# Transformer layer: three-branch attention, gated convolution and routed experts

A Trainium2 kernel in Tile, and a series of changes to it. Each change is traced through the code, then its result is given.

The kernel normalises and transposes `x`, then `h_half` scales each half of it in place and splits it into the float16 pair `hi` and `lo`. `fetch` loads a block of `w_in` into `raw`, scales it on ACT and splits it into `wh` and `wl`, while `job` runs 2 halves of 8 contraction steps with three matmuls each on PE. The tags `wh` and `wl` have two slots and `raw` has three, so a new block waits until an earlier block's readers are done. Data dependencies and slot releases are turned into semaphore waits at the build; `chain` and `tc.issue_after` add order between instructions of one engine. Attention, convolution, the output projection, routing and the experts follow.

## The inputs

The reference program's inputs, by name, type and shape:

~~~text
x: float32 [1, 1024, 1024]
c: float32 [1, 1024]
w_ada: float32 [1, 1024, 6144]
b_ada: float32 [1, 6144]
norm1_w: float32 [1, 1024]
w_in: float32 [1, 1024, 2840]
q_norm_w: float32 [1, 64]
k_norm_w: float32 [1, 3, 64]
cmp_pos_k: float32 [1, 32, 64]
cmp_pos_v: float32 [1, 32, 64]
cmp_k_w1: float32 [1, 2048, 256]
cmp_k_w2: float32 [1, 256, 64]
cmp_v_w1: float32 [1, 2048, 256]
cmp_v_w2: float32 [1, 256, 64]
conv_w: float32 [1, 3, 512]
out_norm_w: float32 [1, 1024]
w_out: float32 [1, 1024, 1024]
rel_bias: float32 [32, 8]
norm2_w: float32 [1, 1024]
w_group: float32 [1, 1024, 8]
b_group: float32 [1, 8]
w_expert: float32 [1, 1024, 64]
b_expert: float32 [1, 64]
w1: float32 [1, 64, 1024, 512]
w3: float32 [1, 64, 1024, 512]
w2: float32 [1, 64, 512, 1024]
~~~

## The kernel

This version passes the check below. Parts that the changes do not touch are left out, as marked.

~~~python
import math
from contextlib import ExitStack
import numpy as np
import concourse.bass as bass
import concourse.tile as tile
from concourse import mybir
F32 = mybir.dt.float32
F32R = mybir.dt.float32r
BF = mybir.dt.bfloat16
F16 = mybir.dt.float16
I32 = mybir.dt.int32
U32 = mybir.dt.uint32
AF = mybir.ActivationFunctionType
ALU = mybir.AluOpType
AX = mybir.AxisListType
PSUM = bass.MemoryType.PSUM
DRAM = bass.MemoryType.DRAM
S = 1024
D = 1024
KT = D // 128
NT = S // 128
HEADS = 8
HD = 64
NCB = 63
NE = 64
FE = 512
EPS = 1e-6
NEG = -60000.0
MFLOOR = -30000.0
WS = 64.0
FILL = (2.75, 0.8)
RING = 8
ADA = 5
XB = 6
MERGE_LAG = 6
LOGS = math.log(1024.0)
CAP = 64
GCAP = 256
VOFF = 1023
VLEN = 2048
RLEN = 384
NREL = VLEN + RLEN
BIG = 1.0e6
N_IN = 2840
# ... lines 45 to 57 left out
def view(ap, off, dims):
    return bass.AP(tensor=ap.tensor, offset=ap.offset + off, ap=[ap.ap[0]] + [list(d) for d in dims])
def tile_layer(tc, A, out, dbg=None):
    nc = tc.nc
    dbg = dbg or {}
    est = ExitStack()
    V, ACT, PE, POOL, SP = nc.vector, nc.scalar, nc.tensor, nc.gpsimd, nc.sync
    const = est.enter_context(tc.tile_pool(name="const", bufs=1))
    dram = est.enter_context(tc.tile_pool(name="scratch", bufs=1, space=DRAM))
    psum_p = tc.tile_pool(name="psum", bufs=2, space=PSUM)
    cur = {"pool": psum_p.__enter__(), "one": None}
    def ps(tag="mx"):
        if cur["one"]:
            return cur["pool"].tile([128, 512], F32, name="ps", tag="ps", bufs=4)
        return cur["pool"].tile([128, 512], F32, name=tag, tag=tag, bufs=2)
    def dump(name, ap):
        if name in dbg:
            SP.dma_start(dbg[name], ap)
    jp = const.tile([128, 128], F32, name="jp")
    POOL.iota(jp, pattern=[[1, 128]], base=0, channel_multiplier=-1, allow_small_or_imprecise_dtypes=True)
    identf = const.tile([128, 128], F32, name="identf")
    V.tensor_scalar(identf, jp, 0.0, None, op0=ALU.is_equal)
    identh = const.tile([128, 128], F16, name="identh")
    V.tensor_scalar(identh, jp, 0.0, None, op0=ALU.is_equal)
    jx = const.tile([128, 128], F32, name="jx")
    POOL.iota(jx, pattern=[[1, 128]], base=-127, channel_multiplier=1, allow_small_or_imprecise_dtypes=True)
    exch = const.tile([128, 128], F16, name="exch")
    V.tensor_scalar(exch, jx, 0.0, None, op0=ALU.is_equal)
    trib = const.tile([128, 128], BF, name="trib")
    V.tensor_scalar(trib, jp, 0.0, None, op0=ALU.is_gt)
    onesb = const.tile([128, 128], BF, name="onesb")
    V.memset(onesb, 1.0)
    ones = const.tile([128, 128], F32, name="ones")
    V.memset(ones, 1.0)
    blk = const.tile([128, 128], F32, name="blk")
# ... lines 93 to 95 left out
    io64 = const.tile([128, 64], F32, name="io64")
    POOL.iota(io64, pattern=[[1, 64]], base=0, channel_multiplier=0, allow_small_or_imprecise_dtypes=True)
    tokid = const.tile([128, NT], F32, name="tokid")
    POOL.iota(tokid, pattern=[[128, NT]], base=0, channel_multiplier=1, allow_small_or_imprecise_dtypes=True)
    epsc = const.tile([128, 1], F32, name="epsc")
    V.memset(epsc, EPS)
    mhalf = const.tile([128, 8], F32, name="mhalf")
    POOL.memset(mhalf, -0.5)
    edge_q = const.tile([128, 128], F16, name="edge_q")
    V.tensor_scalar(edge_q, jp, 0.0, NEG, op0=ALU.is_le, op1=ALU.mult)
    edge_k = const.tile([128, 128], F16, name="edge_k")
    V.tensor_scalar(edge_k, jp, 0.0, NEG, op0=ALU.is_ge, op1=ALU.mult)
    ccol = const.tile([128, KT], F32, name="ccol")
    ACT.dma_start(ccol, A["c"].rearrange("o (p j) -> p (o j)", j=KT))
    vecs = const.tile([39, 128], F32, name="vecs")
    for i, nm in enumerate(("norm1_w", "norm2_w", "out_norm_w")):
        POOL.dma_start(vecs[8 * i:8 * i + 8, :], A[nm].rearrange("o (k p) -> (o k) p", p=128))
    POOL.dma_start(vecs[24:36, :], A["conv_w"][0].rearrange("w (i p) -> (w i) p", p=128))
    for p0 in (0, 64):
        POOL.dma_start(vecs[36:37, p0:p0 + 64], A["q_norm_w"])
        POOL.dma_start(vecs[37:39, p0:p0 + 64], A["k_norm_w"][0, 1:3])
    pv = ps()
    PE.transpose(pv[:, 0:39], vecs, identf[0:39, 0:39])
    vcols = const.tile([128, 39], F32, name="vcols")
    V.tensor_copy(vcols, pv[:, 0:39])
    nwc = vcols[:, 36:39]
    V.tensor_scalar(nwc[:, 0:1], nwc[:, 0:1], HD ** -0.5 / WS, None, op0=ALU.mult)
    V.tensor_scalar(nwc[:, 1:3], nwc[:, 1:3], 1.0 / WS, None, op0=ALU.mult)
    knc = const.tile([128, 64], F32, name="knc")
    POOL.dma_start(knc, A["k_norm_w"][0, 0:1].to_broadcast([128, 64]))
    convw = vcols[:, 24:36].rearrange("p (w i) -> p i w", w=3)
    modc = const.tile([128, 48], F32, name="modc")
    a1 = const.tile([128, KT], F32, name="a1")
    a2 = const.tile([128, KT], F32, name="a2")
    sh2p = const.tile([128, KT], F32, name="sh2p")
    a2p = const.tile([128, KT], F32, name="a2p")
    n2p = const.tile([128, KT], F32, name="n2p")
    POOL.dma_start(n2p.rearrange("p (h k) -> p h k", h=2), A["norm2_w"][0].rearrange("(h p k) -> p h k", h=2, k=4))
    modD = dram.tile([3, 2, D], F32, name="modD")
    SH1, SC1, SH2, SC2 = (modc[:, 0:8], modc[:, 8:16], modc[:, 24:32], modc[:, 32:40])
    rs2 = const.tile([128, NT], F32, name="rs2")
    OF = const.tile([128, NT, NE], BF, name="OF")
    OI = const.tile([128, NT], I32, name="OI")
    relHD = dram.tile([2, 8, NREL], F16, name="relHD")
    nearKD = dram.tile([128, 2, HEADS * 256], F16, name="nearKD")
    nearQD = dram.tile([128, HEADS * 256], F16, name="nearQD")
    relb = const.tile([33, 8], F32, name="relb")
    V.memset(relb[32:33, :], NEG)
    POOL.dma_start(relb[0:32, :], A["rel_bias"])
    relh = const.tile([33, 2, 8], F16, name="relh")
    V.tensor_copy(relh[:, 0, :], relb)
    V.tensor_sub(relh[:, 1, :], relb, relh[:, 0, :])
    def rel_steps(pool):
        for c0 in range(0, NREL, 512):
            n = min(512, NREL - c0)
            oh = pool.tile([33, 512], F16, name="oh", tag="ada")
# ... lines 152 to 156 left out
            rhl = pool.tile([8, 2, 512], F16, name="rhl", tag="ada")
# ... lines 158 to 161 left out
        for i, dst, off in ((0, nearKD[:, 0, :], VOFF - 127), (1, nearKD[:, 1, :], VOFF - 127), (0, nearQD, VLEN)):
            nf = pool.tile([128, HEADS * 256], F16, name="nf", tag="ada")
# ... lines 164 to 167 left out
            nh = pool.tile([128, HEADS * 256], F16, name="nh", tag="ada")
            for c in range(4):
                cs = slice(c * 512, (c + 1) * 512)
                p = ps()
                PE.matmul(p, exch, nf[:, cs], start=True, stop=True)
                ACT.activation(nh[:, cs], p, AF.Copy)
                if c == 1:
                    yield
            POOL.dma_start(dst, nh)
            yield
    mix_p = tc.tile_pool(name="mix", bufs=1, side="right")
    mixp = mix_p.__enter__()
    ht_p = tc.tile_pool(name="hT", bufs=1, side="right")
    ht = ht_p.__enter__()
    hi = ht.tile([128, KT, S], F16, name="hi")
    lo = ht.tile([128, KT, S], F16, name="lo")
    win_p = tc.tile_pool(name="win", bufs=2, side="right")
    win = win_p.__enter__()
    ad_p = tc.tile_pool(name="ada1", bufs=2, side="right")
    ad = ad_p.__enter__()
    tmp_p = tc.tile_pool(name="tmp", bufs=1, side="right")
    tmp = tmp_p.__enter__()
    ACT.preload_act_table_set("natural_log_exp_and_others")
    csig = const.tile([128, KT], F32, name="csig")
    ACT.activation(csig, ccol, AF.Exp, scale=-1.0)
    V.tensor_scalar(csig, csig, 1.0, None, op0=ALU.add)
    V.reciprocal(csig, csig)
    V.tensor_mul(ccol, ccol, csig)
    scb = ad.tile([128, KT, 32], F32, name="scb", bufs=1)
    V.tensor_copy(scb, ccol[:, :, None].to_broadcast([128, KT, 32]))
    modrow = {}
    modr = ad.tile([128, 2, 512], F32, name="modr", bufs=1)
    wada = A["w_ada"][0].rearrange("(p j) n -> p j n", j=KT)
    def ada_first(pool):
        br = pool.tile([1, 2048], F32, name="brow", bufs=1)
        POOL.dma_start(br, A["b_ada"][:, 0:2048])
        ws = []
        for j in range(KT):
            w = pool.tile([128, 2048], F32, name="ada", tag="ada")
            SP.dma_start(w, wada[:, j, 0:2048])
            ws.append(w)
            yield
        p = ps("acc")
        for j in range(-1, KT):
            for h in range(2):
                for c in range(4):
                    o = h * 1024 + c * 256
                    l, r_ = (scb[:, j, :], ws[j][:, o:o + 256]) if j >= 0 else (ones[0:1, 0:32], br[:, o:o + 256])
                    PE.matmul(p[32 * c:32 * c + 32, h * 256:h * 256 + 256], l, r_,
                              start=(j < 0 and h == 0), stop=(j == KT - 1), skip_group_check=True)
        mr = modr[:, 0, :]
        ACT.activation(mr[:, 256:512], p[:, 256:512], AF.Copy)
        V.tensor_copy(mr[:, 0:256], p[:, 0:256])
        pt = ps()
        for t in range(4):
            PE.transpose(pt[:, t * 128:(t + 1) * 128], mr[:, t * 128:(t + 1) * 128], identf)
        V.tensor_copy(modc[:, 0:16].rearrange("p (h c t) -> p h c t", h=2, c=4),
                      pt.rearrange("p (h t c r) -> p h c t r", h=2, t=2, c=4)[:, :, :, :, 0])
        V.scalar_tensor_tensor(a1, SC1, 1.0, vcols[:, 0:8], op0=ALU.add, op1=ALU.mult)
        yield
    def ada_done(s, p):
        modrow[s] = modr[:, s % 2, :]
        ACT.activation(modrow[s], p, AF.Copy)
        POOL.dma_start(modD[s].rearrange("h (c j) -> c h j", c=4), modrow[s][0:128:32, :].rearrange("c (h j) -> c h j", h=2))
        yield
        pt = ps()
        for t in range(4):
            PE.transpose(pt[:, t * 128:(t + 1) * 128], modrow[s][:, t * 128:(t + 1) * 128], identf)
        V.tensor_copy(modc[:, s * 16:(s + 1) * 16].rearrange("p (h c t) -> p h c t", h=2, c=4),
                      pt.rearrange("p (h t c r) -> p h c t r", h=2, t=2, c=4)[:, :, :, :, 0])
    def ada_sums(s):
        p = ps("acc")
        for h in range(2):
            c0 = s * 2048 + h * 1024
            acc = tmp.tile([128, D], F32, name="acc", tag="yz"[h])
            for j in range(KT):
                w = ad.tile([128, D], F32, name="ada", tag="ada")
# ... lines 245 to 250 left out
            br = ad.tile([1, D], F32, name="brow", tag="ada")
            SP.dma_start(br, A["b_ada"][:, c0:c0 + 1024])
            yield
            for l, r in ((ones[0:1, 0:32], br), (ones[:, 0:32], acc)):
                for c in range(4):
                    PE.matmul(p[32 * c:32 * c + 32, h * 256:h * 256 + 256], l, r[:, c * 256:c * 256 + 256],
                              start=(h == 0 and r is br), stop=(r is acc), skip_group_check=True)
        yield from ada_done(s, p)
    def mod_bcast(dst, s, h):
        SP.dma_start(dst, modD[s, h:h + 1, :].to_broadcast([128, D]))
    def in_rows(dst, s, h):
        SP.dma_start(dst.rearrange("p (h k) -> p h k", h=2), modD[s, h].rearrange("(h p k) -> p h k", h=2, k=4))
# ... lines 263 to 267 left out
    ready, heads = {}, {}
    def fetch(idx):
        if idx >= len(blocks) or idx in ready:
            return
        c0 = blocks[idx]
        n = 24 if c0 == GATE0 else 128
        raw = win.tile([128, KT, n], F32, name="raw", tag="raw", bufs=3)
        SP.dma_start(raw, w_in[:, :, c0:c0 + n])
        wh = win.tile([128, KT, n], F16, name="wh", tag="wh")
        with tc.issue_after(heads[1]) if 2 <= idx <= 4 else ExitStack():
            ACT.activation(raw, raw, AF.Copy, scale=WS)
        ACT.activation(wh, raw, AF.Copy)
        wl = win.tile([128, KT, n], F16, name="wl", tag="wl")
        POOL.tensor_sub(wl, raw, wh)
        ready[idx] = (wh, wl)
    posts = []
    def advance():
        for g_ in list(posts):
            if next(g_, posts) is posts:
                posts.remove(g_)
    def job(idx, tags, post):
        fetch(idx)
        wh, wl = ready[idx]
        for b in range(2):
            p = ps(tags[b])
            for k in range(KT):
                m = slice(b * 512, (b + 1) * 512)
                PE.matmul(p, wh[:, k, :], hi[:, k, m], start=(k == 0), stop=False)
                PE.matmul(p, wh[:, k, :], lo[:, k, m], start=False, stop=False)
                PE.matmul(p, wl[:, k, :], hi[:, k, m], start=False, stop=(k == KT - 1))
                if k == 3:
                    if b == 0 and heads.get(1):
                        fetch(idx + 1)
                    advance()
                yield
            g_ = post(p, b)
            if next(g_, posts) is not posts:
                advance()
                posts.append(g_)
            else:
                advance()
    x_rows = A["x"][0]
    xTs = [[mixp.tile([128, 4, 512], F32, name="xT", tag=f"m{b}{i}") for i in range(2)] for b in range(2)]
    head_p = tc.tile_pool(name="head", bufs=1)
    hp = head_p.__enter__()
    ada0_p = tc.tile_pool(name="ada0", bufs=ADA)
    ap0 = ada0_p.__enter__()
    ssq = hp.tile([128, NT], F32, name="ssq")
    rs1 = hp.tile([128, NT], F32, name="rs1")
    def x_load(t):
        xt = hp.tile([128, D], F32, name="xt", bufs=XB)
        SP.dma_start(xt, x_rows[t * 128:(t + 1) * 128, :])
        return xt
    def x_tile(t, xt):
        junk = hp.tile([128, D], BF, name="junk")
        ACT.activation(junk, xt, AF.Square, accum_out=ssq[:, t:t + 1])
        V.tensor_scalar(rs1[:, t:t + 1], ssq[:, t:t + 1], 1.0 / D, EPS, op0=ALU.mult, op1=ALU.add)
        POOL.tensor_tensor(rs1[:, t:t + 1], rs1[:, t:t + 1], mhalf[:, 0:1], op=ALU.pow)
        V.tensor_scalar(xt, xt, rs1[:, t:t + 1], None, op0=ALU.mult)
        for k0 in (0, 4):
            p = ps(("pp", "st")[k0 // 4])
            for k in range(4):
                PE.transpose(p[:, k * 128:(k + 1) * 128], xt[:, (k0 + k) * 128:(k0 + k + 1) * 128], identf)
            dst = xTs[t // 4][k0 // 4][:, :, t % 4 * 128:(t % 4 + 1) * 128]
            src = p.rearrange("p (k n) -> p k n", k=4)
            if k0:
                ACT.activation(dst, src, AF.Copy)
            else:
                V.tensor_copy(dst, src)
    last_h = {}
    def chain(key, make):
        with tc.issue_after(last_h[key]) if key in last_h else ExitStack():
            i_ = make()
        last_h[key] = i_.ins
    def h_half(b):
        m = slice(b * 512, (b + 1) * 512)
        def scaled(k):
            if k < KT:
                xk = xTs[b][k // 4][:, k % 4, :]
                if k % 2:
                    chain("a", lambda: ACT.activation(xk, xk, AF.Identity, scale=a1[:, k:k + 1], bias=SH1[:, k:k + 1]))
                else:
                    chain("v", lambda: V.tensor_scalar(xk, xk, a1[:, k:k + 1], SH1[:, k:k + 1],
                                                       op0=ALU.mult, op1=ALU.add))
        scaled(0)
        for k in range(KT):
            xk = xTs[b][k // 4][:, k % 4, :]
            chain("a", lambda: ACT.activation(hi[:, k, m], xk, AF.Copy))
            heads[b] = last_h["a"]
            if k == 0:
                scaled(1)
            scaled(k + 2)
            chain("v", lambda: V.tensor_sub(lo[:, k, m], xk, hi[:, k, m]))
            yield
# ... lines 362 to 364 left out
    for j in range(KT):
        next(ada)
        if j in (2, 4):
            fetch(j // 2 - 1)
    next(ada)
    jobs = [job(i, ("pp", "st"), (lambda i: lambda p, b: cmp_post(i)(p, b))(i)) for i in range(2)]
    for _ in h_half(0):
        for steps in jobs:
            next(steps)
    for _ in h_half(1):
        pass
    fetch(2)
    ada0_p.__exit__(None, None, None)
    head_p.__exit__(None, None, None)
    def later_mod():
        yield from rel_steps(ad)
        yield from ada_sums(1)
        yield from ada_sums(2)
        yield
        V.scalar_tensor_tensor(a2, SC2, 1.0, vcols[:, 8:16], op0=ALU.add, op1=ALU.mult)
        in_rows(sh2p, 1, 1)
        in_rows(a2p, 2, 0)
        V.scalar_tensor_tensor(a2p, a2p, 1.0, n2p, op0=ALU.add, op1=ALU.mult)
    mod_steps = later_mod()
    MH = [mixp.tile([128, KT, 512], F16, name="MH", tag=f"m{b}0") for b in range(2)]
    ML = [mixp.tile([128, KT, 512], F16, name="ML", tag=f"m{b}1") for b in range(2)]
    qa = est.enter_context(tc.tile_pool(name="qa", bufs=1, reuse_waits="tile"))
    tab0 = qa.tile([128, 2, 8], F32, name="tab0")
    crow = qa.tile([128, 1, 8], F32, name="crow")
# ... lines 394 to 396 left out
    attn_p = tc.tile_pool(name="attn", bufs=1)
    at = attn_p.__enter__()
    KA = [at.tile([128, NT, 2, 128], F16, name=f"KA{g}") for g in range(2)]
    KB = [at.tile([128, NT, 2, 128], F16, name=f"KB{g}") for g in range(2)]
    KAc = [at.tile([128, 64], F16, name=f"KAc{g}") for g in range(2)]
    KBc = [at.tile([128, 64], F16, name=f"KBc{g}") for g in range(2)]
    VH = [at.tile([128, NT, 2, 65], F16, name=f"VH{b}") for b in range(2)]
    VL = [at.tile([128, NT, 2, 64], F16, name=f"VL{b}") for b in range(2)]
    VCH = [at.tile([63, 65], F16, name=f"VCH{g}") for g in range(2)]
    VCL = [at.tile([63, 64], F16, name=f"VCL{g}") for g in range(2)]
    QA = [(qa, at)[b].tile([128, HEADS, 512], F16, name=f"QA{b}", tag=f"q{b}") for b in range(2)]
    gates = at.tile([128, NT, 24], F32, name="gates")
    sel = at.tile([3, 3], F32, name="sel")
    V.tensor_scalar(sel, jp[0:3, 0:3], 0.0, None, op0=ALU.is_equal)
    def attn_constants():
        for b in range(2):
            V.memset(VH[b][:, :, :, 64:65], 1.0)
        for g in range(2):
            V.memset(VCH[g][:, 64:65], 1.0)
            V.memset(KB[g][64:128], 0.0)
            for b in range(2):
                V.tensor_copy(KB[g][64:67, :, b, :], sel[:, b:b + 1][:, :, None].to_broadcast([3, NT, 128]))
            V.memset(KBc[g][64:128, :], 0.0)
            V.tensor_copy(KBc[g][64:67, :], sel[:, 2:3].to_broadcast([3, 64]))
    cmp_p = tc.tile_pool(name="cmp", bufs=1)
    cp = cmp_p.__enter__()
    Sg = {}
    cmp_left = {0, 1}
    def cmp_post(kvi):
        pw, w1n, w2n = (("cmp_pos_k", "cmp_k_w1", "cmp_k_w2"), ("cmp_pos_v", "cmp_v_w1", "cmp_v_w2"))[kvi]
        def post(p, b):
            if b == 0:
                Sg[kvi] = [cp.tile([128, S], F32, name=f"S{g}") for g in range(2)]
            for g in range(2):
                src = p[g * 64:g * 64 + 64, :]
                V.tensor_scalar(Sg[kvi][g][0:64, b * 512:(b + 1) * 512], src, 1.0 / WS, None, op0=ALU.mult)
                if b == 0:
                    ACT.activation(Sg[kvi][g][64:128, 0:511], src[:, 1:512], AF.Copy, scale=1.0 / WS)
                else:
                    ACT.activation(Sg[kvi][g][64:128, 511:1023], src, AF.Copy, scale=1.0 / WS)
            if b == 0:
                return
            while kvi == 1 and 0 in cmp_left:
                yield
            posr = cp.tile([16, 128], F32, name="posr")
            POOL.dma_start(posr, A[pw][0].rearrange("(a r) d -> a (r d)", r=2))
            w2t = cp.tile([128, 2, 64], F32, name="w2t")
# ... lines 444 to 446 left out
            def w1_load(i):
                w1t = cp.tile([128, 4, 256], F32, name="w1t", bufs=3)
                POOL.dma_start(w1t, w1v[:, 4 * i:4 * i + 4, :])
                w1s.append(w1t)
# ... lines 451 to 455 left out
            pos2 = cp.tile([128, 16], F32, name="pos2")
            V.tensor_copy(pos2, pt[:, 0:16])
            Z = cp.tile([128, 16, 128], F32, name="Z")
            for g in range(2):
                V.memset(Z[:, :, g * 64 + 63:g * 64 + 64], 0.0)
                V.tensor_tensor(Z[:, :, g * 64:g * 64 + 63], view(Sg[kvi][g][:, :], 16 * 62, [[2, 16], [-16, 63]]),
                                pos2[:, :, None].to_broadcast([128, 16, 63]), op=ALU.add)
            yield
            yield
# ... lines 465 to 474 left out
            hid = cp.tile([128, 2, 128], F32, name="hid")
            for t in range(2):
                e = cp.tile([128, 128], F32, name="e")
                ACT.activation(e, ph[t], AF.Exp, scale=-1.0)
                V.tensor_scalar(e, e, 1.0, None, op0=ALU.add)
                V.reciprocal(e, e)
                V.tensor_mul(hid[:, t, :], ph[t], e)
            yield
            if kvi == 0:
# ... lines 484 to 486 left out
                sk = cp.tile([128, 2], F32, name="sk")
                jk = cp.tile([128, 64], F32, name="jk")
                ACT.activation(jk, pk[:, 0:64], AF.Square, accum_out=sk[:, 0:1])
                V.tensor_scalar(sk[:, 0:1], sk[:, 0:1], 1.0 / HD, EPS, op0=ALU.mult, op1=ALU.add)
                POOL.tensor_tensor(sk[:, 1:2], sk[:, 0:1], mhalf[:, 0:1], op=ALU.pow)
                V.scalar_tensor_tensor(jk, pk[:, 0:64], sk[:, 1:2], knc, op0=ALU.mult, op1=ALU.mult)
                yield
                pt = ps()
                PE.transpose(pt[0:64, 0:128], jk, identf)
                for g in range(2):
                    kf = cp.tile([64, 64], F32, name="kf")
# ... lines 498 to 512 left out
    def square(src, scale):
        sq = tmp.tile([128, 512], F32, name="sq", bufs=2)
        ACT.activation(sq, src, AF.Square, scale=scale)
        return sq
    def rstd_of(sq):
        m = ps()
        PE.matmul(m, blk, sq, start=True, stop=True)
        r = tmp.tile([128, 512], F32, name="r")
        ACT.activation(r, m, AF.Ln, bias=epsc)
        ACT.activation(r, r, AF.Exp, scale=-0.5)
        t = tmp.tile([128, 512], F32, name="t")
        ACT.activation(t, r, AF.Square)
        V.scalar_tensor_tensor(t, m, EPS, t, op0=ALU.add, op1=ALU.mult)
        V.tensor_scalar(t, t, -0.5, 1.5, op0=ALU.mult, op1=ALU.add)
        V.tensor_mul(r, r, t)
        return r
    def key_post(br):
        def post(p, b):
            sq = square(p, 1.0 / WS)
            yield
            r = rstd_of(sq)
            kn = tmp.tile([128, 512], F32, name="kn", tag="f", bufs=2)
            V.scalar_tensor_tensor(kn, p, nwc[:, 1 + br:2 + br], r, op0=ALU.mult, op1=ALU.mult)
            for g in range(2):
                gs = slice(g * 64, g * 64 + 64)
                src = kn[gs, :].rearrange("p (j n) -> p j n", j=4)
                js = slice(b * 4, b * 4 + 4)
                ACT.activation(KA[g][0:64, js, br, :], src, AF.Copy)
                ACT.activation(KA[g][64:128, js, br, :], src, AF.Copy)
                POOL.tensor_sub(KB[g][0:64, js, br, :], src, KA[g][gs, js, br, :])
        return post
    def value_post(br):
        def post(p, b):
            vt = tmp.tile([128, 512], F32, name="vt", tag="f", bufs=2)
            ACT.activation(vt, p, AF.Copy, scale=1.0 / WS)
            yield
            pt = ps()
            for j in range(4):
                PE.transpose(pt[:, j * 128:(j + 1) * 128], vt[:, j * 128:(j + 1) * 128], identf)
            src = pt.rearrange("p (j g d) -> p j g d", j=4, g=2)
            vh = VH[br][:, b * 4:b * 4 + 4, :, 0:64]
            ACT.activation(vh, src, AF.Copy)
            V.tensor_sub(VL[br][:, b * 4:b * 4 + 4], src, vh)
        return post
    def query_post(i):
        def post(p, b):
            sq = square(p, 1.0 / WS)
            yield
            r = rstd_of(sq)
            qf = tmp.tile([128, 512], F32, name="qf", tag="f", bufs=2)
            V.scalar_tensor_tensor(qf, p, nwc[:, 0:1], r, op0=ALU.mult, op1=ALU.mult)
            for o in range(2):
                a0, a1_ = 64 * o, 64 * o + 64
                dst = QA[b][:, 2 * i + o, :]
                ACT.activation(dst[a0:a1_], qf[a0:a1_], AF.Copy)
                POOL.tensor_sub(dst[64 - a0:128 - a0], qf[a0:a1_], dst[a0:a1_])
        return post
    def gate_job(idx):
        fetch(idx)
        wh, wl = ready[idx]
        p = ps("st")
        for t in range(NT):
            m = slice(t * 128, (t + 1) * 128)
            o = p[:, t * 24:(t + 1) * 24]
            for k in range(KT):
                PE.matmul(o, hi[:, k, m], wh[:, k, :], start=(k == 0), stop=False)
                PE.matmul(o, hi[:, k, m], wl[:, k, :], start=False, stop=False)
                PE.matmul(o, lo[:, k, m], wh[:, k, :], start=False, stop=(k == KT - 1))
            if t == 3:
                fetch(idx + 1)
                advance()
        gf = gates.rearrange("p t c -> p (t c)")
        ACT.activation(gf, p[:, 0:NT * 24], AF.Exp, scale=-1.0 / WS)
        V.tensor_scalar(gf, gf, 1.0, None, op0=ALU.add)
        V.reciprocal(gf, gf)
    def first_job(steps):
        for n_, _ in enumerate(steps):
            if n_ % 3 == 2:
                next(mod_steps, None)
    for idx, post in enumerate([cmp_post(0), cmp_post(1), key_post(0), value_post(0), key_post(1), value_post(1),
                                query_post(0)]):
        first_job(jobs[idx] if idx < 2 else job(idx, ("pp", "st"), post))
        if idx == 0:
            attn_constants()
    while cmp_left:
        advance()
    cmp_p.__exit__(None, None, None)
    aw_p = tc.tile_pool(name="aw", bufs=2)
    aw = aw_p.__enter__()
    def conv_steps():
        for i in range(4):
            z = tmp.tile([128, S + 2], F32, name="z")
            V.memset(z[:, 0:2], 0.0)
            y = tmp.tile([128, S], F32, name="y")
            def c_post(p, b, z=z):
                ACT.activation(z[:, 2 + b * 512:2 + (b + 1) * 512], p, AF.Copy, scale=WS ** -3)
                yield
            def u_post(p, b, i=i, z=z, y=y):
                zs = z[:, 2 + b * 512:2 + (b + 1) * 512]
                V.tensor_mul(zs, p, zs)
                ys = y[:, b * 512:(b + 1) * 512]
                V.tensor_scalar(ys, zs, convw[:, i, 2:3], None, op0=ALU.mult)
                for w in (1, 0):
                    V.scalar_tensor_tensor(ys, z[:, b * 512 + w:b * 512 + w + 512], convw[:, i, w:w + 1], ys,
                                           op0=ALU.mult, op1=ALU.add)
                yield
            def b_post(p, b, i=i, y=y):
                ys = y[:, b * 512:(b + 1) * 512]
                V.tensor_mul(ys, p, ys)
                sq = square(ys, 1.0)
                yield
                yield
                r = rstd_of(sq)
                V.tensor_mul(ys, ys, r)
                ACT.activation(MH[b][:, 4 + i, :], ys, AF.Copy)
                V.tensor_sub(ML[b][:, 4 + i, :], ys, MH[b][:, 4 + i, :])
            for n_, post in enumerate((c_post, u_post, b_post)):
# ... lines 630 to 635 left out
    QBs = [aw.tile([128, 512], F16, name=f"QB{i}", bufs=1) for i in range(2)]
    for q in QBs:
        V.memset(q[64:128, :], 0.0)
    Tcs = [aw.tile([128, 512], F16, name=f"Tc{i}", bufs=1) for i in range(2)]
    for q in Tcs:
        V.memset(q, 0.0)
    ident2 = aw.tile([128, 63], F16, name="ident2", bufs=1)
    V.tensor_copy(ident2, identh[:, 0:63])
    V.tensor_add(ident2, ident2, identh[:, 64:127])
    def prepare(u):
# ... lines 646 to 649 left out
        QB = QBs[u % 2]
        V.tensor_copy(QB[0:64, :], tq[hp:hp + 64, :])
        nearK = aw.tile([128, 2, 256], F16, name="nearK")
        SP.dma_start(nearK, nearKD[:, :, h * 256:(h + 1) * 256])
        nearQ = aw.tile([128, 256], F16, name="nearQ")
# ... lines 655 to 661 left out
        M = aw.tile([128, 4, 3], F32, name="M")
        parts = aw.tile([128, 4, 2, 4], F32, name="parts")
        V.memset(parts, MFLOOR)
        for ii in range(4):
# ... lines 666 to 673 left out
            for b_ in range(2):
                jq = aw.tile([128, 256], F16, name="jq", bufs=1)
# ... lines 676 to 708 left out
        Mh = aw.tile([128, 4, 3], F16, name="Mh")
# ... lines 710 to 718 left out
    def weights(p, rows, c):
        P = aw.tile([128, 512], F32, name="P", bufs=4)
        ACT.activation(P[0:rows, c], p[0:rows, c], AF.Exp)
        PH = aw.tile([128, 512], F16, name="PH", bufs=4)
        ACT.activation(PH[0:rows, c], p[0:rows, c], AF.Exp)
        PL = aw.tile([128, 512], F16, name="PL", bufs=4)
        eng = V if slot[0] % 6 in (0, 3) else POOL
        slot[0] += 1
        eng.tensor_sub(PL[0:rows, c], P[0:rows, c], PH[0:rows, c])
        return PH, PL
    def take(u, acc, n, gi):
        half, h = units[u]
        av = acc[:, 0:260].rearrange("p (i c) -> p i c", i=4)
        r = aw.tile([128, 4], F32, name="rr")
# ... lines 733 to 735 left out
        if n == 0 and h % 2 == 0:
            oNs[u // 2] = aw.tile([128, 4, 128], F32, name="oN")
# ... lines 738 to 741 left out
        else:
            ot = aw.tile([128, 4, 64], F32, name="ot")
            V.tensor_tensor(ot, av[:, :, 0:64], rb, op=ALU.mult)
            POOL.tensor_tensor(dst, dst, ot, op=ALU.add)
    def slots_of(u):
        half = units[u][0]
        jl = half * 4 + 3
        return [(u, b, j, j == 0, j == jl) for b in range(2) for j in range(jl + 1)] + [(u, 2, 0, True, True)]
# ... lines 750 to 797 left out
    def merge(pr):
# ... lines 799 to 802 left out
        sq = aw.tile([128, 512], F32, name="osq", bufs=1)
        ACT.activation(sq, of, AF.Square)
        so = aw.tile([128, 8], F32, name="so")
# ... lines 806 to 830 left out
    def stream():
# ... lines 832 to 838 left out
        for nm, e, kp, w in order:
            for h in range(2):
                for u in range(2):
# ... lines 842 to 844 left out
                    w_ = pool.tile([128, kp, w], F32, name="wr", tag=tag, bufs=RING if tag == "ring" else 1)
# ... lines 846 to 851 left out
    def hold(n):
        for _ in range(n):
            next(pieces)
    def load(nm, e):
        while (nm, e, 1) not in wring:
            next(pieces)
    x1D = dram.tile([S, D], F32, name="x1D")
    tabD = dram.tile([8 * GCAP, 8], F32, name="tabD")
# ... lines 860 to 862 left out
    R = {}
    def open_second_half():
        for p_ in (tmp_p, ad_p, win_p, ht_p):
            p_.__exit__(None, None, None)
        R["wo_p"] = tc.tile_pool(name="wo", bufs=1, side="right")
        R["wo"] = R["wo_p"].__enter__()
        R["rt_p"] = tc.tile_pool(name="rt", bufs=2, side="right")
        R["rt"] = R["rt_p"].__enter__()
    def out_prepare():
        wop, rt = R["wo"], R["rt"]
        WH = R["WH"] = [wop.tile([128, 4, D], F16, name=f"WH{i}", tag=f"w{i}0") for i in range(2)]
        WL = R["WL"] = [wop.tile([128, 4, D], F16, name=f"WL{i}", tag=f"w{i}1") for i in range(2)]
        g1bc = rt.tile([128, D], F32, name="g1bc", tag="xp", bufs=4)
# ... lines 876 to 878 left out
        def load(k):
            wr = rt.tile([128, D], F32, name="x1", bufs=3)
            SP.dma_start(wr, A["w_out"][0, k * 128:(k + 1) * 128, :])
            wrs.append(wr)
# ... lines 883 to 894 left out
        fill = rt.tile([128, 16, 8], F32, name="fill", bufs=1)
# ... lines 896 to 899 left out
        WR = R["WR"] = rt.tile([128, KT, 72], F32, name="WR", bufs=1)
        POOL.dma_start(WR[:, :, 0:8], A["w_group"][0].rearrange("(k p) n -> p k n", p=128))
        POOL.dma_start(WR[:, :, 8:72], A["w_expert"][0].rearrange("(k p) n -> p k n", p=128))
        rb = rt.tile([1, 72], F32, name="rb", bufs=1)
# ... lines 904 to 908 left out
        for k in range(KT):
            shb = rt.tile([128, 128], F32, name="shb")
            V.tensor_copy(shb, SH2[:, k:k + 1].to_broadcast([128, 128]))
            PE.matmul(pb[:, 0:72], shb, WR[:, k, :], start=False, stop=(k == KT - 1))
        R["io"] = rt.tile([128, GCAP], BF, name="io", bufs=1)
        POOL.iota(R["io"], pattern=[[1, GCAP]], base=0, channel_multiplier=0, allow_small_or_imprecise_dtypes=True)
        R["rbias"] = rt.tile([128, 72], F32, name="rbias", bufs=1)
# ... lines 916 to 919 left out
    def out_part(t, ks):
        rows = slice(t * 128, (t + 1) * 128)
        if t not in x1s:
            x1s[t] = R["rt"].tile([128, D], F32, name="x1" if t < 4 else "xp", bufs=3 if t < 4 else 4)
# ... lines 924 to 937 left out
    def logits(t, tags):
# ... lines 939 to 942 left out
        jk = rt.tile([128, D], BF, name="jk2", bufs=1)
# ... lines 944 to 947 left out
        xt = rt.tile([128, KT, 128], F32, name="xt2", tag="x1", bufs=3)
# ... lines 949 to 962 left out
        if hb not in Ls:
            Ls[hb] = rt.tile([128, 4, 72], F32, name="L")
        V.scalar_tensor_tensor(Ls[hb][:, t % 4, :], pl[:, 0:72], s2, R["rbias"], op0=ALU.mult, op1=ALU.add)
    scats, kept = [], {}
    def route(hb):
        rt = R["rt"]
        if hb == 0:
            R["GA"] = rt.tile([128, NT, 72], BF, name="GA", bufs=1)
        GA = R["GA"]
        tag = "st" if hb else "pp"
        ts = slice(4 * hb, 4 * hb + 4)
        L = Ls[hb]
        def tile_(n, name, ty=F32):
            return rt.tile([128, 4, n], ty, name=name, bufs=1)
        def wide(ap, n):
            return ap.to_broadcast([128, 4, n])
        def row(ap):
            return ap[:, None, :].to_broadcast([128, 4, ap.shape[-1]])
# ... lines 981 to 984 left out
        W = qa.tile([128, 4, 24], F32, name=f"W{hb}")
# ... lines 986 to 988 left out
        G = tile_(8, "G")
# ... lines 990 to 993 left out
        el = rt.tile([128, 4, 8, 8], F32, name="el", bufs=1)
# ... lines 995 to 1004 left out
        eo = rt.tile([128, 4, 2, 8], F32, name="eo", bufs=1)
# ... lines 1006 to 1022 left out
        if hb == 0:
            R["GS"] = rt.tile([128, 72], BF, name="GS", bufs=1)
# ... lines 1025 to 1034 left out
        pay = qa.tile([128, 4, 8], F32, name=f"pay{hb}")
# ... lines 1036 to 1039 left out
        pay3 = rt.tile([128, 4, 3, 8], BF, name="pay3", bufs=1)
# ... lines 1041 to 1066 left out
        for i in range(4):
            oh = rt.tile([128, GCAP], BF, name="oh0")
# ... lines 1069 to 1075 left out
        else:
            t1 = rt.tile([128, 2, 8], F32, name="t1", bufs=1)
# ... lines 1078 to 1080 left out
        pidx = qa.tile([128, 4, 1], I32, name=f"pidx{hb}")
        V.tensor_tensor(pidx, t0, far, op=ALU.add)
        kept[hb] = W, pay, pidx
    def scatter(hb):
        W, pay, pidx = kept[hb]
        for i in range(4):
            sc = POOL.indirect_dma_start(out=tabD, out_offset=bass.IndirectOffsetOnAxis(ap=pidx[:, i, :], axis=0),
                                         in_=pay[:, i, :], in_offset=None, bounds_check=8 * GCAP - 1, oob_is_err=False)
            for o_ in scats:
                tc.declare_no_dep(sc.ins, o_.ins, reason="different rows")
            scats.append(sc)
    def leftover(hb):
        W = kept[hb][0]
# ... lines 1094 to 1100 left out
        for dst, val in ((R["OW"][:, ts, :], w01), (OF[:, ts, :], ok)):
            es = []
            for i in range(2):
                e = mo.tile([128, 4, NE], F32, name=f"e{i}", tag="tt")
# ... lines 1105 to 1129 left out
    ORDER = (4, 5, 6, 7, 0, 1, 2, 3)
    LAG = 2
# ... lines 1132 to 1181 left out
    R["late"] = late = est.enter_context(tc.tile_pool(name="late", bufs=1, reuse_waits="tile"))
    io512 = late.tile([128, 512], F16, name="io512")
    POOL.iota(io512, pattern=[[1, 512]], base=0, channel_multiplier=0, allow_small_or_imprecise_dtypes=True)
    ring_p = tc.tile_pool(name="ring", bufs=RING, reuse_waits="tile")
# ... lines 1186 to 1199 left out
    psum_p = tc.tile_pool(name="psumB", bufs=8, space=PSUM, reuse_waits="tile")
    cur["pool"], cur["one"] = psum_p.__enter__(), True
    def overflow():
# ... lines 1203 to 1205 left out
        fcol = late.tile([64, 2], F32, name="fcol")
        V.tensor_scalar(fcol[:, 0:1], pf[0:64, 0:1], 0.5, None, op0=ALU.is_gt)
        fb = late.tile([64, 1], BF, name="fb")
# ... lines 1209 to 1211 left out
        PO = late.tile([64, 64], F32, name="PO")
# ... lines 1213 to 1218 left out
        lst = late.tile([1, 72], I32, name="lst")
# ... lines 1220 to 1224 left out
    mo_p = tc.tile_pool(name="mo", bufs=2, side="right", reuse_waits="tile")
    mo = mo_p.__enter__()
    xgs = [mo.tile([128, 2, D], F32, name="xg0", bufs=1)]
    POOL.memset(xgs[0], 0.0)
    tab = mo.tile([128, 14, 8], F32, name="tab", bufs=1)
    toki0 = mo.tile([128, 2], I32, name="toki0", bufs=1)
    V.tensor_copy(toki0, tab0[:, :, 0])
    toki = mo.tile([128, 14], I32, name="toki", bufs=1)
    def row_of(ca):
        return (tab0[:, ca, :], toki0[:, ca:ca + 1]) if ca < 2 else (tab[:, ca - 2, :], toki[:, ca - 2:ca - 1])
    out_rows = out[0]
    oscat = []
    def silu_mul(hid, h1, h3):
        ACT.activation(hid, h1, AF.Silu)
        V.tensor_mul(hid, h3, hid)
    gathers = []
    SL = {}
    def rows_in(g):
        if g == 1:
            xgs.append(R["ring"].tile([128, 2, D], F32, name="xg1", tag="rxg", bufs=1))
            POOL.memset(xgs[1], 0.0)
        for a in range(2):
            gathers.append(POOL.indirect_dma_start(
                out=xgs[g % 2][:, a, :], out_offset=None, in_=x1D,
                in_offset=bass.IndirectOffsetOnAxis(ap=row_of(2 * g + a)[1], axis=0),
                bounds_check=S - 1, oob_is_err=False))
    def group(g):
        xg = xgs[g % 2]
        Sm = mo.tile([128, 2, 512], F16, name="Sm", bufs=1)
        Sw = mo.tile([128, 2, 512], F32, name="Sw")
        xh = mo.tile([128, 2, 2, 4, 128], F16, name="xh", bufs=1)
        xl = mo.tile([128, 2, 2, 4, 128], F16, name="xl", bufs=1)
        rows = [row_of(2 * g + a)[0] for a in range(2)]
        for a in range(2):
            tb = rows[a]
            t6 = mo.tile([128, 512], F16, name="t6", bufs=1)
# ... lines 1261 to 1268 left out
        for a in range(2):
            tb = rows[a]
            tt = mo.tile([128, 512], F32, name="tt")
# ... lines 1272 to 1274 left out
        SL[g] = xg, Sm, Sw, xh, xl
    def pe(ins):
        return tc.keep_in_program_order(ins)
    xs_of, up_of, hT_of, y_of, CT_of, sums_of = {}, {}, {}, {}, {}, {}
    def take_in(P):
        g, sl = P // 4, slice(P % 4 * 128, (P % 4 + 1) * 128)
        xg, Sm, Sw, xh, xl = SL[g]
        xs = xs_of[P] = mo.tile([128, KT, 128], F32, name="xs", bufs=1)
# ... lines 1283 to 1297 left out
    def up(P):
        xs = xs_of.pop(P)
        hp_ = {}
        for nm in ("w1", "w3"):
            hp_[nm] = ps()
            for k in range(KT):
                for u in range(2):
                    pe(PE.matmul(hp_[nm][64 * u:64 * u + 64, :], xs[:, k, 64 * u:64 * u + 64],
                                 wring[nm, 2 * P + u, k // 4][:, k % 4, :], start=(k == 0), stop=(k == KT - 1)))
        hid = mo.tile([128, FE], F32, name="hid", bufs=1)
        silu_mul(hid, hp_["w1"], hp_["w3"])
        up_of[P] = hid
    def down(P):
        hT = hT_of.pop(P)
        y = y_of[P] = mo.tile([128, D], F32, name="y", bufs=1)
        for n in range(2):
            q = ps()
            for f in range(4):
                for u in range(2):
                    pe(PE.matmul(q[64 * u:64 * u + 64, :], hT[:, f, 64 * u:64 * u + 64],
                                 wring["w2", 2 * P + u, f // 2][:, f % 2, n * 512:(n + 1) * 512],
                                 start=(f == 0), stop=(f == 3)))
            V.tensor_mul(y[:, n * 512:(n + 1) * 512], q, R["g2bc"][:, n * 512:(n + 1) * 512])
    def turn(P):
        hid = up_of.pop(P)
        q = ps()
        for f in range(4):
            o_ = (f // 2) * 256 + f % 2
            pe(PE.transpose(q[:, f * 128:(f + 1) * 128], hid[:, o_:o_ + 255:2], identf))
        hT = hT_of[P] = mo.tile([128, 4, 128], F32, name="hT", bufs=1)
        V.tensor_copy(hT, q.rearrange("p (f n) -> p f n", f=4))
    def turn_weights(P):
        Sw, sl = SL[P // 4][2], slice(P % 4 * 128, (P % 4 + 1) * 128)
        q = ps()
        for a in range(2):
            pe(PE.transpose(q[:, a * 128:(a + 1) * 128], Sw[:, a, sl], identf))
        CT = CT_of[P] = mo.tile([128, 2, 128], F32, name="CT")
        ACT.activation(CT, q[:, 0:256].rearrange("p (a n) -> p a n", a=2), AF.Copy)
    def give(P):
        g, p = P // 4, P % 4
        y, CT = y_of.pop(P), CT_of.pop(P)
        if p == 0:
            sums_of[g] = [[cur["pool"].tile([128, 512], F32, name=f"sum{a}{n}", bufs=1) for n in range(2)] for a in range(2)]
# ... lines 1341 to 1366 left out
    for P in range(NE // 2 + 1):
# ... lines 1368 to 1372 left out
        if P == 0:
            lt = late.tile([128, 2 * D], F32, name="lt", tag="late", bufs=1)
# ... lines 1375 to 1397 left out
    with tc.tile_pool(name="gen", bufs=1) as gn:
        some = nc.values_load(lst[0:1, 66:67], min_val=0, max_val=1)
        with tc.For_i(0, some, 1) as i:
            for t in range(NT):
                x1 = gn.tile([128, D], F32, name="x1g", bufs=2)
# ... lines 1403 to 1406 left out
        with tc.For_i(0, cnt, 1) as i:
            e = nc.values_load(lst[0:1, bass.ds(i + 1, 1)], min_val=0, max_val=NE - 1)
            wt = {}
            for nm in ("w1", "w3"):
                wt[nm] = gn.tile([128, KT, FE], F32, name=nm + "g")
                SP.dma_start(wt[nm], A[nm][0, bass.ds(e, 1)].rearrange("o (k p) n -> p (o k) n", p=128))
            wt["w2"] = gn.tile([128, 4, D], F32, name="w2g")
            SP.dma_start(wt["w2"], A["w2"][0, bass.ds(e, 1)].rearrange("o (k p) n -> p (o k) n", p=128))
            ow = gn.tile([128, NT], F32, name="ow")
            V.tensor_copy(ow[:, :, None], R["OW"][:, :, bass.ds(e, 1)])
            for t in range(NT):
                rows = slice(t * 128, (t + 1) * 128)
                x1 = gn.tile([128, D], F32, name="x1g", bufs=2)
                SP.dma_start(x1, x1D[rows, :])
                og = gn.tile([128, D], F32, name="og", bufs=2)
                SP.dma_start(og, out[0, rows, :])
                V.tensor_scalar(x1, x1, rs2[:, t:t + 1], None, op0=ALU.mult)
                xs = gn.tile([128, KT, 128], F32, name="xsg")
# ... lines 1425 to 1438 left out
                hid = gn.tile([128, FE], F32, name="hidg")
# ... lines 1440 to 1443 left out
                hT = gn.tile([128, 4, 128], F32, name="hTg")
                V.tensor_copy(hT, q.rearrange("p (f n) -> p f n", f=4))
                for n in range(2):
# ... lines 1447 to 1450 left out
                    yt = gn.tile([128, 512], F32, name="yt")
# ... lines 1452 to 1456 left out
_INS = ['x', 'c', 'w_ada', 'b_ada', 'norm1_w', 'w_in', 'q_norm_w', 'k_norm_w', 'cmp_pos_k', 'cmp_pos_v',
        'cmp_k_w1', 'cmp_k_w2', 'cmp_v_w1', 'cmp_v_w2', 'conv_w', 'out_norm_w', 'w_out', 'rel_bias',
        'norm2_w', 'w_group', 'b_group', 'w_expert', 'b_expert', 'w1', 'w3', 'w2']
def kernel(**inputs):
# ... lines 1461 to 1464 left out
    for name in _INS + ["buckets"]:
        a = head_dist_table() if name == "buckets" else np.ascontiguousarray(inputs[name])
        arrays[f"in_{name}_dram"] = a
        A[name] = nc.dram_tensor(f"in_{name}_dram", a.shape, mybir.dt.from_np(a.dtype), kind="ExternalInput").ap()
    out = nc.dram_tensor("out_0_dram", (1, S, D), F32, kind="ExternalOutput").ap()
# ... lines 1470 to 1474 left out
~~~

## The check

Each version is built for the chip and then run in the instruction-level simulator with its race detector on. The run must end, and the outputs must be finite and agree with the reference within bounds. A version can fail by a data race (a PSUM bank conflict among them), a semaphore race, a deadlock, NaN or inf, wrong values, a read of memory that it has not written, or a refusal by the build. The simulator fills memory that was never written with NaN and refuses most reads of bytes that still belong to an earlier tile. Tile gives a tile its slot at its first write; tiles of one tag take their slots in the order in which the code first writes them, while other ready work may be reordered; a deadlock over slots is found when the kernel is built.

## Change 1, to the kernel above

This one passes the check and is taken as given; a later change starts from it.

~~~diff
--- before.py
+++ after.py
@@ -274,7 +274,7 @@
         raw = win.tile([128, KT, n], F32, name="raw", tag="raw", bufs=3)
         SP.dma_start(raw, w_in[:, :, c0:c0 + n])
         wh = win.tile([128, KT, n], F16, name="wh", tag="wh")
-        with tc.issue_after(heads[1]) if 2 <= idx <= 4 else ExitStack():
+        with tc.issue_after(heads[0]) if idx == 2 else ExitStack():
             ACT.activation(raw, raw, AF.Copy, scale=WS)
         ACT.activation(wh, raw, AF.Copy)
         wl = win.tile([128, KT, n], F16, name="wl", tag="wl")
@@ -296,7 +296,7 @@
                 PE.matmul(p, wh[:, k, :], lo[:, k, m], start=False, stop=False)
                 PE.matmul(p, wl[:, k, :], hi[:, k, m], start=False, stop=(k == KT - 1))
                 if k == 3:
-                    if b == 0 and heads.get(1):
+                    if b == 0:
                         fetch(idx + 1)
                     advance()
                 yield
@@ -345,10 +345,10 @@
             if k < KT:
                 xk = xTs[b][k // 4][:, k % 4, :]
                 if k % 2:
-                    chain("a", lambda: ACT.activation(xk, xk, AF.Identity, scale=a1[:, k:k + 1], bias=SH1[:, k:k + 1]))
+                    i_ = ACT.activation(xk, xk, AF.Identity, scale=a1[:, k:k + 1], bias=SH1[:, k:k + 1])
                 else:
-                    chain("v", lambda: V.tensor_scalar(xk, xk, a1[:, k:k + 1], SH1[:, k:k + 1],
-                                                       op0=ALU.mult, op1=ALU.add))
+                    i_ = V.tensor_scalar(xk, xk, a1[:, k:k + 1], SH1[:, k:k + 1], op0=ALU.mult, op1=ALU.add)
+                tc.keep_in_program_order(i_)
         scaled(0)
         for k in range(KT):
             xk = xTs[b][k // 4][:, k % 4, :]
@@ -373,7 +373,6 @@
             next(steps)
     for _ in h_half(1):
         pass
-    fetch(2)
     ada0_p.__exit__(None, None, None)
     head_p.__exit__(None, None, None)
     def later_mod():
~~~

## Change 2, to the kernel above

~~~diff
--- before.py
+++ after.py
@@ -274,7 +274,7 @@
         raw = win.tile([128, KT, n], F32, name="raw", tag="raw", bufs=3)
         SP.dma_start(raw, w_in[:, :, c0:c0 + n])
         wh = win.tile([128, KT, n], F16, name="wh", tag="wh")
-        with tc.issue_after(heads[1]) if 2 <= idx <= 4 else ExitStack():
+        with tc.issue_after(heads[0]) if idx == 2 else ExitStack():
             ACT.activation(raw, raw, AF.Copy, scale=WS)
         ACT.activation(wh, raw, AF.Copy)
         wl = win.tile([128, KT, n], F16, name="wl", tag="wl")
@@ -296,7 +296,7 @@
                 PE.matmul(p, wh[:, k, :], lo[:, k, m], start=False, stop=False)
                 PE.matmul(p, wl[:, k, :], hi[:, k, m], start=False, stop=(k == KT - 1))
                 if k == 3:
-                    if b == 0 and heads.get(1):
+                    if b == 0:
                         fetch(idx + 1)
                     advance()
                 yield
@@ -373,7 +373,6 @@
             next(steps)
     for _ in h_half(1):
         pass
-    fetch(2)
     ada0_p.__exit__(None, None, None)
     head_p.__exit__(None, None, None)
     def later_mod():
~~~

Block 2 is fetched from `jobs[1]` during `h_half(0)` rather than after `h_half(1)`, and in `fetch` only its `raw` scaling keeps an `issue_after` edge, now to `heads[0]`. Two things are to be checked: whether `heads[0]` is set and names an earlier ACT instruction when `fetch(2)` runs, and whether block 2's `wh` can wait for its slot without blocking the chained `hi` writes of `h_half(1)`.

`h_half(0)` sets `heads[b] = last_h["a"]` directly after each `hi` copy and yields at the end of the step. `jobs[1]` does its `k == 3` step after the fourth yield, so `heads[0]` is the `hi` copy of `k` 3, an ACT instruction already traced. At the same step `jobs[0]` calls `fetch(1)`, which returns because 1 is in `ready`. Blocks 0 and 1 take the `ExitStack()` branch, so `heads[0]` is never looked up before it is set.

The `with` covers only `ACT.activation(raw, raw, AF.Copy, scale=WS)`; block 2's `wh` write has no added edge and waits for one of two slots, held by blocks 0 and 1. `chain("a", ...)` gives each instruction after the first one edge, to `last_h["a"]`, and that holds only `hi` copies and odd `scaled` steps. The `hi` copy of `k` 4 thus follows `scaled(5)`, and the chain runs on through `h_half(1)` without naming block 2. These copies may pass the waiting write; `jobs[0]` then completes its 16 steps and frees the slot.

Verdict: it passes the check.

Result: the version passed the check.

## Change 3, on top of change 1

~~~diff
--- before.py
+++ after.py
@@ -352,12 +352,13 @@
         scaled(0)
         for k in range(KT):
             xk = xTs[b][k // 4][:, k % 4, :]
-            chain("a", lambda: ACT.activation(hi[:, k, m], xk, AF.Copy))
-            heads[b] = last_h["a"]
+            head = ACT.activation(hi[:, k, m], xk, AF.Copy)
+            tc.keep_in_program_order(head)
             if k == 0:
                 scaled(1)
             scaled(k + 2)
-            chain("v", lambda: V.tensor_sub(lo[:, k, m], xk, hi[:, k, m]))
+            tc.keep_in_program_order(V.tensor_sub(lo[:, k, m], xk, hi[:, k, m]))
+            heads[b] = head.ins
             yield
     ada = ada_first(ap0)
     for t in range(NT):
~~~

In `h_half`, the `hi` copy and the `lo` subtraction use `tc.keep_in_program_order` instead of `chain`, and `heads[b]` is taken from the `hi` copy. Two things are to be checked: whether the kept order lets `h_half(1)` proceed while block 2's `wh` and `wl` await slots that `jobs[0]` releases, and whether `heads[0]` names an already traced ACT instruction when `fetch(2)` uses it.

`jobs[1]` calls `fetch(2)` in its `k == 3` step, after the fourth yield of `h_half(0)`. The last ACT instruction it traces is `ACT.activation(wh, raw, AF.Copy)`, and the next one on ACT is `head` of `k` 4 in `h_half(0)`, on which `tc.keep_in_program_order(head)` now stands. That `hi` copy is held behind block 2's `wh` write, and the copies after it, all of `h_half(1)` included, stand behind it in turn.

`wh` has `bufs=2`, and blocks 0 and 1 hold both slots. `jobs[0]` frees block 0's slot after 16 steps, but only `hi[:, 0:4, 0:512]` can be written, so it stops after 4. Its fifth step needs `hi` of `k` 4; that copy waits for block 2's `wh` write; that write waits for block 0's slot; that slot waits for `jobs[0]`. The circle is closed.

`heads[0]` is sound: `heads[b] = head.ins` runs before the yield, so it names the `hi` copy of `k` 3. The edge to it stands on the `raw` scaling alone and cannot open the circle, so the build finds a deadlock.

Verdict: it deadlocks.

Result: the version deadlocked.

~~~text
DeadlockException: Deadlock detected!
Tile raw_1048 (needed by I-1049, InstDMACopy from kernel.py::275) is waiting for a slot of tag 'raw' (without tag= or offset=, a tile's tag is its name) of pool 'win' (bufs=3); all of that tag's slots are held by raw_478, raw_747, raw_895.
Tile w1t_754 (needed by I-755, InstDMACopy from kernel.py::449) is waiting for a slot of tag 'w1t' (without tag= or offset=, a tile's tag is its name) of pool 'cmp' (bufs=3); all of that tag's slots are held by w1t_634, w1t_636, w1t_638.
Tile w2t_964 (needed by I-965, InstDMACopy from kernel.py::444) is waiting for a slot of tag 'w2t' (without tag= or offset=, a tile's tag is its name) of pool 'cmp' (bufs=1); all of that tag's slots are held by w2t_632.
[cut]
~~~

## Change 4, to the kernel above

~~~diff
--- before.py
+++ after.py
@@ -373,7 +373,6 @@
             next(steps)
     for _ in h_half(1):
         pass
-    fetch(2)
     ada0_p.__exit__(None, None, None)
     head_p.__exit__(None, None, None)
     def later_mod():
~~~

The explicit `fetch(2)` after `h_half(1)` is removed, which leaves block 2 to be fetched by a later call in `job`. Two things are to be checked: whether some call reaches `fetch(2)` before `ready[2]` is read, given the `heads.get(1)` test, and whether block 2's `raw`, `wh` and `wl` still get their slots in an order that the build can schedule.

In the loop over `h_half(0)` both jobs pass `k == 3` with `b == 0` while `heads` holds only key 0, so `heads.get(1)` is `None` and neither calls `fetch(idx + 1)`. Their second halves have `b == 1` and skip the call too. The next job is `job(2, ("pp", "st"), post)`, whose first line is `fetch(idx)`; only after it comes `wh, wl = ready[idx]`. By then `h_half(1)` has set `heads[1]`, so `tc.issue_after(heads[1])` has its instruction, and `ready[2]` exists when it is read.

Blocks 0 and 1 use two of three `raw` slots, so block 2's load takes the third without a wait. Its `wh` and `wl` need block 0's slots, and every reader of those, block 0's `POOL.tensor_sub` and the 48 matmuls of `jobs[0]`, is traced before `fetch(2)`. Those matmuls depend on `hi` and `lo`, and `h_half` depends on nothing from block 2. At `k == 3` of its first half `job(2)` fetches block 3, whose `wh` follows block 2's. The tags are thus first written in block order, and each wait points to earlier work.

Verdict: it passes the check.

Result: the version passed the check.
